# A change to a kernel

A Trainium2 kernel in raw Bass. Each change is traced through the code before it is run; then its result is given, and at the end why.

## The inputs

From the reference program:

~~~python
D_MODEL = 2048
BATCH = 1
SEQ = 256
DEPTH = 1
CHUNK = 64
EPS = 1e-6
A_HEADS = 8
A_DK = 128
A_DV = 128
A_CONV = 4
A_QK = A_HEADS * A_DK
A_V = A_HEADS * A_DV
B_HEADS = 4
B_DK = 128
B_DV = 256
B_GATE_RANK = 16
B_GATE_NORM = 16.0
B_QK = B_HEADS * B_DK
B_V = B_HEADS * B_DV
N_GROUPS = 4
EXP_PER_GROUP = 8
N_EXPERTS = N_GROUPS * EXP_PER_GROUP
TOPK_IN_GROUP = 2
D_FF_EXPERT = 512
ROW_BLOCK = 128
IN_SPLITS = (A_QK, A_QK, A_V, A_V, A_HEADS, A_HEADS,
             B_QK, B_QK, B_V, B_V, B_GATE_RANK, D_MODEL, D_MODEL)
IN_COLS = 2 * A_QK + 2 * A_V + 2 * A_HEADS + 2 * B_QK + 2 * B_V + B_GATE_RANK + 2 * D_MODEL
kernel_name = "hybrid_gdn_gla_hiermoe_block"
_drawn_inputs = setup_inputs
def setup_inputs(seed: int = 0) -> dict:
    key = jax.random.key(seed)
    ks = jax.random.split(key, 24)
    L, D = DEPTH, D_MODEL
    nrm = jax.random.normal
    dt = jnp.exp(jax.random.uniform(ks[4], (L, A_HEADS)) * (jnp.log(0.1) - jnp.log(0.001)) + jnp.log(0.001))
    return {
        "x": nrm(ks[0], (BATCH, SEQ, D), jnp.float32),
        "norm_mix": 1.0 + 0.01 * nrm(ks[1], (L, D)),
        "w_in": nrm(ks[2], (L, D, IN_COLS)) * D ** -0.5,
        "conv_a": nrm(ks[3], (L, A_CONV, 2 * A_QK + A_V)) * A_CONV ** -0.5,
        "a_log": jnp.log(jax.random.uniform(ks[5], (L, A_HEADS), minval=1.0, maxval=16.0)),
        "dt_bias": dt + jnp.log(-jnp.expm1(-dt)),
        "a_norm": 1.0 + 0.01 * nrm(ks[6], (L, A_DV)),
        "w_gk2": nrm(ks[7], (L, B_GATE_RANK, B_QK)) * B_GATE_RANK ** -0.5,
        "b_gk": 0.1 * nrm(ks[8], (L, B_QK)),
        "b_norm": 1.0 + 0.01 * nrm(ks[9], (L, B_DV)),
        "w_oa": nrm(ks[10], (L, A_V, D)) * A_V ** -0.5,
        "w_ob": nrm(ks[11], (L, B_V, D)) * B_V ** -0.5,
        "w_out": nrm(ks[12], (L, D, D)) * D ** -0.5,
        "norm_ffn": 1.0 + 0.01 * nrm(ks[13], (L, D)),
        "w_rg": nrm(ks[14], (L, D, N_GROUPS)) * D ** -0.5,
        "b_rg": 0.01 * nrm(ks[15], (L, N_GROUPS)),
        "w_re": nrm(ks[16], (L, D, N_GROUPS, EXP_PER_GROUP)) * D ** -0.5,
        "b_re": 0.01 * nrm(ks[17], (L, N_GROUPS, EXP_PER_GROUP)),
        "w1": nrm(ks[18], (L, N_EXPERTS, D, D_FF_EXPERT)) * D ** -0.5,
        "w3": nrm(ks[19], (L, N_EXPERTS, D, D_FF_EXPERT)) * D ** -0.5,
        "w2": nrm(ks[20], (L, N_EXPERTS, D_FF_EXPERT, D)) * D_FF_EXPERT ** -0.5,
        "norm_final": 1.0 + 0.01 * nrm(ks[21], (D,)),
    }
def setup_inputs(seed=0):
    import zlib
    import numpy as np
    out = dict(_drawn_inputs(seed))
    spreads = {}
    factors = {'norm_mix': 3.005,
     'a_norm': 8.0,
     'b_norm': 4.419,
     'norm_ffn': 3.853,
     'b_rg': 64.0,
     'b_re': 39.336,
     'norm_final': 30.522}
    for name, (base, spread) in spreads.items():
        noise = np.random.default_rng([zlib.crc32(name.encode()), seed]).standard_normal(out[name].shape)
        drawn = base * np.exp(spread * noise) if base else spread * noise
        out[name] = __import__('jax').numpy.asarray(drawn.astype(out[name].dtype))
    for name, factor in factors.items():
        out[name] = (out[name] * factor).astype(out[name].dtype)
    return out
~~~

## The kernel

This version passes the check below. Parts that the changes do not touch are left out, as marked.

~~~python
from contextlib import ExitStack
import concourse.bass as bass
from concourse import mybir
F32 = mybir.dt.float32
F32R = mybir.dt.float32r
I32 = mybir.dt.int32
ALU = mybir.AluOpType
ACT = mybir.ActivationFunctionType
AX = mybir.AxisListType
P = 128
D = 2048
SEQ = 256
NM = SEQ // P
KT = D // P
CB = 512
NC = D // CB
HT = KT // 2
# ... lines 18 to 24 stand in the diff
B_HEADS, B_DK, B_DV, RANK = 4, 128, 256, 16
GATE_NORM = 16.0
GH = 4
NG = A_HEADS // GH
GU = GH * NM
QSCALE = float(A_D) ** -0.5
# ... lines 31 to 44 left out
NE = GROUPS * EPG
FF = 512
FT = FF // P
CAP = 64
PAIRS = NE // 2
# ... lines 50 to 52 left out
BLOCKS = ([("gla", i, C_BQ + CB * i) for i in range(6)]
          + [("gdn0", i, c) for i, c in enumerate((C_AQ, C_AK, C_AV, C_AZ))]
          + [("gdn1", i, c + CB) for i, c in enumerate((C_AQ, C_AK, C_AV))]
          + [("gateB", i, C_MB + CB * i) for i in range(PRE)]
          + [("gdn1", 3, C_AZ + CB)]
          + [("gateA", i, C_MA + CB * i) for i in range(NC)])
RING_A = 3
NSPLIT = 2
RING_M = 16
MS = CT * CB
# ... lines 63 to 68 stand in the diff
             + [f"{w}{b}" for b in LEVELS[1:-1] for w in ("Y", "dU", "dT")]
             + ["Y64", "dU64", "wT", "u0", "S", "v1", "oi", "o", "oaT"])
STEPS = GLA_STEPS + [f"{s}.{g}" for g in range(NG) for s in GDN_STEPS]
FIRST_BLOCKS = 2
SPAN_BLOCKS = [7, 4 + PRE, 1 + NC]
# ... lines 74 to 96 left out
def build(nc, x, norm_mix, w_in, conv_a, a_log, dt_bias, a_norm, w_gk2, b_gk, b_norm, w_oa, w_ob, w_out,
          norm_ffn, w_rg, b_rg, w_re, b_re, w1, w3, w2, norm_final, y):
    x_v = x[0].rearrange("(m p) d -> p m d", p=P)
    y_v = y[0].rearrange("(m p) d -> p m d", p=P)
    win_v = w_in[0].rearrange("(p k) n -> p k n", k=KT)
    wout_v = w_out[0].rearrange("(k p) n -> p k n", p=P)
    woa_v = w_oa[0].rearrange("(k p) n -> p k n", p=P)
    wob_v = w_ob[0].rearrange("(k p) n -> p k n", p=P)
# ... lines 105 to 111 stand in the diff
            if name not in semaphores:
                semaphores[name] = ctx.enter_context(nc.semaphore(name))
            return semaphores[name]
        FREE = 53200
        ARENA = nc.sbuf_base + (-nc.sbuf_base) % 32
        arena = ctx.enter_context(nc.sbuf_tensor("arena", [P, FREE], F32))
        rounds_i = ctx.enter_context(nc.sbuf_tensor("rounds_i", [P, 2], I32))
        def cut(at, size):
            return arena[:, at:at + size], at + size
        def split_tensor(name, at, size):
            t = nc.alloc_sbuf_tensor_at(name, [P, size], F32R, offset=ARENA + 4 * at)
            return t[:, :]
# ... lines 124 to 127 left out
        OAB = H1 + KT * SEQ
        oaT_f, at = cut(OAB, A_HEADS * SEQ)
        obT_f, at = cut(at, A_HEADS * SEQ)
# ... lines 131 to 135 left out
        ringA, at = cut(RA, RING_A * CHUNK)
# ... lines 137 to 145 left out
        ringM = [arena[:, a:a + MS] for a in slot_at]
        consts = at
        x1 = arena[:, OAB:OAB + NM * D].rearrange("p (m d) -> p m d", m=NM)
        at = consts
        ident, at = cut(at, P)
        upT, at = cut(at, P)
        ones, at = cut(at, P)
        iota, at = cut(at, CAP)
# ... lines 154 to 157 left out
        wsm, at = cut(at, KT * (GROUPS + NE))
        cw, at = cut(at, 3 * A_HEADS * TAPS)
        zs, at = cut(at, NM * NSM)
        nmix, at = cut(at, KT)
        nffn, at = cut(at, KT)
        anorm, at = cut(at, 1)
        bnorm, at = cut(at, 2)
        bgk, at = cut(at, B_HEADS)
        alog, at = cut(at, A_HEADS)
        dtb, at = cut(at, A_HEADS)
        half16 = NM * A_HEADS
        beta, at = cut(at, half16)
        gdec, at = cut(at, half16)
        xa, at = cut(at, half16)
        na, at = cut(at, half16)
        gcol, at = cut(at, half16)
        gdif, at = cut(at, half16)
        eg, at = cut(at, half16)
        ekd, at = cut(at, half16)
        bhalf, at = cut(at, half16)
        beg, at = cut(at, half16)
        ss1, at = cut(at, NM)
        rstd, at = cut(at, NM)
        rstdh, at = cut(at, NM)
        ssqk, at = cut(at, 16)
        rqk, at = cut(at, 16)
        rms, at = cut(at, 16)
        rmf, at = cut(at, 16)
        pw, at = cut(at, 16)
        ss2, at = cut(at, NM)
        rstd2, at = cut(at, NM)
        nfft, at = cut(at, KT)
        ssp, at = cut(at, NM * NC)
        brg, at = cut(at, GROUPS)
        bre, at = cut(at, NE)
# ... lines 193 to 196 left out
        at = RM
        Z1_AT = at
        Z1, at = cut(at, 6 * NM * CB)
# ... lines 200 to 221 left out
        def zsl(which, i):
# ... lines 223 to 226 left out
            base = {"gla": Z1, "gdn0": Z0, "gdn1": Z1}[which]
            return base[:, i * NM * CB:(i + 1) * NM * CB].rearrange("p (m n) -> p m n", m=NM)
        at = RM + EARLY_SLOTS * MS
        x1c = []
        for i in range(2):
            t, at = cut(at, CT * SEQ)
            x1c.append(t.rearrange("p (k t) -> p k t", k=CT))
        sqs, at = cut(at, CB)
        assert at <= RA, (at, RA)
        h2, _ = cut(H1, NM * D)
        h2 = h2.rearrange("p (m k c) -> p m k c", m=NM, k=KT)
        at = SPLIT0
        xeT = []
# ... lines 240 to 252 stand in the diff
        Mt, at = cut(at, NM * NE)
        assert at <= consts, (at, consts)
# ... lines 255 to 271 stand in the diff
        tb = arena[:, MRG:MRG + NM * CB].rearrange("p (m n) -> p m n", m=NM)
        tyb = arena[:, MRG + 1024:MRG + 2048].rearrange("p (m n) -> p m n", m=NM)
        psum = ctx.enter_context(nc.psum_tensor("psum", [P, 8 * CB], F32))
        def bank(i, n=CB):
            return psum[:, i * CB:i * CB + n]
        def pair(step):
            return psum[:, (4 + 2 * (STEPS.index(step) % 2)) * CB:(4 + 2 * (STEPS.index(step) % 2)) * CB + 2 * CB]
        def drained(step):
            base, _, g = step.partition(".")
            g = int(g or 0)
            if base[0] == "Y" and base != "Y1":
# ... lines 283 to 296 left out
        def wait(eng, what):
            eng.wait_ge(sem(what[0]), what[1])
# ... lines 299 to 313 left out
        class Splitter:
# ... lines 315 to 329 left out
            def before(self, step, most=CHUNKS):
                i = STEPS.index(step)
                end, last = chunks_before(i), chunks_before(i - 1) if i else 0
# ... lines 333 to 339 left out
        def _(sp):
            sp.dma_start(xs0[:, 0, :], x_v[:, 0, :]).then_inc(sem("x_in0"), 16)
            sp.dma_start(nmix, norm_mix[0].rearrange("(p k) -> p k", k=KT)).then_inc(sem("nmix_in"), 16)
            sp.dma_start(xs0[:, 1, :], x_v[:, 1, :]).then_inc(sem("x_in1"), 16)
            def load(x, src):
                if x >= RING_A:
                    sp.wait_ge(sem("w_lo"), x - RING_A + 1)
# ... lines 347 to 362 left out
            for c in range(NC):
                if c == 1:
                    wait(sp, ("o_lo", 2))
                    for m in range(NM):
                        sp.dma_start(x1[:, m, :], x_v[:, m, :]).then_inc(sem("x_back"), 16)
# ... lines 368 to 371 left out
            def load_pair(pair, n, u, lo, hi, first=False):
                for j in range(lo, hi):
                    part, e = divmod(j, 2)
                    v, q = ((w1_v, w3_v, w2_v)[part // 4], part % 4)
                    slot = (PER_PAIR * u + j) % RING_M
                    if not first:
                        sp.wait_ge(sem("slotM_free"), n * PER_PAIR + (PER_PAIR * u + j + 1))
                    sp.dma_start(ringM[slot], v[bass.ds(pair * 2 + e, 1), :, q * MS:(q + 1) * MS]
                                 .rearrange("a p n -> (a p) n")).then_inc(sem(f"slotM{slot // 2}"), 16)
            wait(sp, ("mT", NC))
            load_pair(0, 0, 0, 0, EARLY_SLOTS, first=True)
            wait(sp, ("w_lo", CHUNKS))
            load_pair(0, 0, 0, EARLY_SLOTS, EARLY_SLOTS + RING_A, first=True)
            wait(sp, ("chunk", CHUNKS))
            load_pair(0, 0, 0, EARLY_SLOTS + RING_A, RING_M - 1, first=True)
            wait(sp, ("ss2", 1))
            wait(sp, ("logits", NC))
            load_pair(0, 0, 0, RING_M - 1, RING_M, first=True)
            wait(sp, ("rounds_ready", 1))
# ... lines 391 to 419 stand in the diff
            def link(ins):
                links[0] += 1
                ins.then_inc(sem("pool_link"), 1)
                pool.wait_ge(sem("pool_link"), links[0])
            nc.gpsimd.memset(ident, 0.0)
            nc.gpsimd.memset(ones, 1.0)
            nc.gpsimd.memset(pw, -0.5)
            link(nc.gpsimd.memset(upT, 1.0))
            nc.gpsimd.affine_select(out=ident, in_=ident, compare_op=ALU.not_equal, fill=1.0, base=0,
                                    pattern=[[-1, P]], channel_multiplier=1).then_inc(sem("ident"), 1)
            link(nc.gpsimd.affine_select(out=upT, in_=upT, compare_op=ALU.is_ge, fill=0.0, base=0,
                                         pattern=[[1, P]], channel_multiplier=-1))
            def small(dst, src, name):
                pool.dma_start(dst, src, allow_slow_non_contiguous=True).then_inc(sem(name), 16)
# ... lines 434 to 446 left out
            def masks(upper):
# ... lines 448 to 450 left out
                for part in range(2):
                    for b in LEVELS:
                        mb = P // (2 * b)
                        if upper:
                            base, st = ((-1000, [[-2 * b, mb], [1000, 2], [0, b]]) if part == 0
                                        else (b - 1, [[2 * b, mb], [0, 2], [0, b]]))
                        else:
                            base, st = ((-b, [[-2 * b, mb], [-1000, 2], [0, b]]) if part == 0
# ... lines 459 to 474 left out
            nc.gpsimd.tensor_tensor(rmf[:, 0:8], rms[:, 0:8], pw[:, 0:8], ALU.pow).then_inc(sem("b_rf"), 1)
            wait(pool, ("attn", len(LEVELS)))
            masks(upper=False)
            for g in range(NG):
# ... lines 479 to 501 left out
                nc.gpsimd.tensor_tensor(rqk, ssqk, pw, ALU.pow).then_inc(sem("rqk"), 1)
# ... lines 503 to 536 left out
            wait(pool, ("ss2", 1))
            link(nc.gpsimd.tensor_scalar(ss2, ss2, 1.0 / D, EPS, ALU.mult, ALU.add))
            nc.gpsimd.tensor_tensor(rstd2, ss2, pw[:, 0:NM], ALU.pow).then_inc(sem("rstd2"), 1)
            wait(pool, ("rounds_ready", 1))
            rounds = pool.value_load(rounds_i[0:1, 0:1], min_val=1, max_val=SEQ // CAP)
# ... lines 542 to 544 left out
            with pool.Fori(0, rounds) as r:
                with pool.Fori(0, PAIRS) as p:
                    n = r * PAIRS + p
                    pool.wait_ge(sem("gath"), n * 4 + 4)
                    pool.wait_ge(sem("combT"), n + 1)
                    for m in range(NM):
                        i = nc.gpsimd.tensor_tensor(
                            s4[:, m], io, pos[:, bass.ds(m * NE + 2 * p, 2)].unsqueeze(2).to_broadcast([P, 2, CAP]),
                            ALU.subtract)
                    pool.drain()
                    nc.gpsimd.tensor_scalar(sel, sel, 0.0, None, ALU.is_equal).then_inc(sem("sel"), 1)
                    pool.wait_ge(sem("sel"), n + 1)
                    for m in range(NM):
                        i = nc.gpsimd.tensor_tensor(
                            g4[:, m], s4[:, m],
                            Wt[:, bass.ds(m * NE + 2 * p, 2)].unsqueeze(2).to_broadcast([P, 2, CAP]), ALU.mult)
                    i.then_inc(sem("selg"), 1)
# ... lines 562 to 578 stand in the diff
                act.wait_ge(sem(f"raw{x % RING_A}"), 16 * (x // RING_A + 1))
                if x >= NSPLIT:
                    act.wait_ge(sem("chunk"), x - NSPLIT + 1)
                nc.scalar.activation(w_hi[x % NSPLIT], ringA[:, x % RING_A, :], ACT.Copy).then_inc(sem("w_hi"), 1)
            def evac(b):
# ... lines 584 to 592 left out
                for m in range(NM):
                    if which in ("gateA", "gateB"):
                        j = nc.scalar.activation(dst[:, m, :], bank(2 * (b % 2) + m), ACT.Tanh,
                                                 scale=rstdh[:, m:m + 1])
                    else:
                        j = nc.scalar.activation(dst[:, m, :], bank(2 * (b % 2) + m), ACT.Copy,
                                                 scale=rstd[:, m:m + 1])
# ... lines 600 to 603 left out
            for m in range(NM):
                act.wait_ge(sem(f"x_in{m}"), 16)
                nc.scalar.activation(Z1[:, m * D:(m + 1) * D], xs0[:, m, :], ACT.Square,
                                     accum_out=ss1[:, m:m + 1]).then_inc(sem("ss1"), 1)
            sp_ = Splitter(high, evac)
            act.wait_ge(sem("nmix_in"), 16)
            for i in range(8):
                act.wait_ge(sem("xTp"), i + 1)
                for k in range(2):
                    j = nc.scalar.activation(hTh[:, 2 * i + k, :], bank(i)[:, k * SEQ:(k + 1) * SEQ], ACT.Copy,
                                             scale=nmix[:, 2 * i + k:2 * i + k + 1])
# ... lines 615 to 627 left out
            nc.scalar.activation(mh(beta), zs3[:, :, 0:A_HEADS], ACT.Tanh, scale=0.5).then_inc(sem("tbeta"), 1)
# ... lines 629 to 648 left out
            nc.scalar.activation(T_["bqT"], pair("bqT"), ACT.Copy, scale=QSCALE).then_inc(sem("bqT"), 1)
            for i, b in enumerate(LEVELS):
# ... lines 651 to 655 left out
                nc.scalar.activation(T_["bE"], T_["bE"], ACT.Exp, scale=1.0 / GATE_NORM).then_inc(sem("bE"), 1)
# ... lines 657 to 660 left out
            nc.scalar.activation(T_["bE"], T_["bE"], ACT.Exp, scale=1.0 / GATE_NORM).then_inc(sem("bE"), 1)
            result("kd")
            nc.scalar.activation(T_["kdtok"], pair("kd")[:, 0:512], ACT.Copy).then_inc(sem("kdtok"), 1)
            result("bS")
            nc.scalar.activation(T_["bS"], pair("bS"), ACT.Copy).then_inc(sem("bS"), 1)
            bg = Z1[:, 4 * 1024:6 * 1024]
            nc.scalar.activation(T_["bth"], bg, ACT.Tanh, scale=0.5).then_inc(sem("bth"), 1)
# ... lines 668 to 674 left out
            nc.scalar.activation(T_["bkT"], T_["bo"][:, 1024:2048], ACT.Square).then_inc(sem("b_sq"), 1)
            for g in range(NG):
# ... lines 677 to 683 left out
                for i, w in ((0, "zqT"), (2, "zvT")):
                    result(w + s)
                    nc.scalar.activation(zg[i][:, :, TAPS - 1:], pair(w + s).rearrange("p (h t) -> p h t", h=GH),
                                         ACT.Copy).then_inc(sem(w), 1)
# ... lines 688 to 690 left out
                for i in range(3):
                    for h in range(GH):
                        j = nc.scalar.activation(c[i].rearrange("p (h t) -> p h t", h=GH)[:, h, :],
                                                 zg[i][:, h, 0:SEQ], ACT.Copy,
                                                 scale=cwv[:, i, g * GH + h, 0:1])
                    j.then_inc(sem("tap0"), 1)
                for i in range(3):
                    sp_.before("ssq" + s, most=2 if i else 3)
                    act.wait_ge(sem("conv"), 3 * g + i + 1)
                    nc.scalar.activation(T_[f"zT{i}"][:, 0:1024], c[i], ACT.Tanh, scale=0.5).then_inc(sem("tconv"), 1)
                wait(act, ("Dn", g + 1))
                nc.scalar.activation(T_["Dm"], T_["Dm"], ACT.Exp, scale=-1.0).then_inc(sem("expD"), 1)
                wait(act, ("DTn", g + 1))
                nc.scalar.activation(T_["DT"], T_["DT"], ACT.Exp).then_inc(sem("expDT"), 1)
                for i in range(2):
                    act.wait_ge(sem("silu"), 3 * g + i + 1)
                    nc.scalar.activation(T_[f"zT{i}"][:, 0:1024], c[i], ACT.Square).then_inc(sem("sq"), 1)
                result("khT" + s)
                nc.scalar.activation(T_["zT1"][:, 0:1024], pair("khT" + s), ACT.Copy).then_inc(sem("khT"), 1)
                for i, b in enumerate(LEVELS[1:]):
                    result(f"Y{b}" + s)
                    nc.scalar.activation(T_["Y"], pair(f"Y{b}" + s), ACT.Copy).then_inc(sem("Y"), 1)
# ... lines 713 to 718 left out
                nc.scalar.activation(T_["T"][:, 0:512], pair("u0" + s)[:, 0:512], ACT.Copy).then_inc(sem("u0"), 1)
                result("S" + s)
                nc.scalar.activation(T_["aS"], pair("S" + s)[:, 0:512], ACT.Copy).then_inc(sem("a_S"), 1)
                result("v1" + s)
                nc.scalar.activation(T_["T"][:, 512:1024], pair("v1" + s)[:, 0:512], ACT.Copy).then_inc(sem("v1"), 1)
                nc.scalar.activation(T_["L1"], Zb[:, 3 * 1024:4 * 1024], ACT.Tanh, scale=0.5).then_inc(sem("tz"), 1)
                sp_.before("o" + s)
                wait(act, ("a_o", g + 1))
                nc.scalar.activation(T_["zT1"][:, 0:1024], T_["Y"], ACT.Square).then_inc(sem("a_sq"), 1)
# ... lines 728 to 730 left out
            for i, o in enumerate((oaT_f, obT_f)):
                nc.scalar.activation(o_hi[i], o, ACT.Copy).then_inc(sem("o_hi"), 1)
            def high_columns(j):
                c = MERGE[j][0]
                act.wait_ge(sem("mTp"), j + 1)
                nc.scalar.activation(hTh[:, CT * c:CT * (c + 1), :].rearrange("p k t -> p (k t)"),
                                     psum[:, 6 * CB:8 * CB], ACT.Copy, scale=0.5).then_inc(sem("mTh"), 1)
# ... lines 738 to 751 left out
            for c in range(NC):
                sp_.follow(min(CH_MERGE + BCH * (c + 1) + 1, CHUNKS))
                act.wait_ge(sem("x1"), 2 * (c + 1))
                for m in range(NM):
                    if c or m:
                        act.wait_ge(sem("sq2"), NM * c + m)
                    nc.scalar.activation(sqs, x1[:, m, c * CB:(c + 1) * CB], ACT.Square,
                                         accum_out=ssp[:, m * NC + c:m * NC + c + 1]).then_inc(sem("sq2"), 1)
                wait(act, ("x1Tp", c + 1))
                nc.scalar.activation(x1c[c % 2].rearrange("p k t -> p (k t)"), psum[:, 4 * CB:6 * CB], ACT.Copy)\
                    .then_inc(sem("x1T"), 1)
            wait(act, ("rstd2", 1))
            for m in range(NM):
                nc.scalar.activation(h2[:, m], x1[:, m, :].rearrange("p (c k) -> p k c", k=KT), ACT.Copy,
                                     scale=rstd2[:, m:m + 1]).then_inc(sem("h2"), 1)
            wait(act, ("r_d", 1))
            nc.scalar.activation(rt["ed"], rt["d"], ACT.Exp).then_inc(sem("r_exp"), 1)
            wait(act, ("r_dm", 1))
            nc.scalar.activation(rt["e2"], rt["dm"], ACT.Exp).then_inc(sem("r_exp"), 1)
            wait(act, ("rounds_ready", 1))
# ... lines 772 to 827 stand in the diff
            def link(ins):
                links[0] += 1
                ins.then_inc(sem("dve_link"), 1)
                dve.wait_ge(sem("dve_link"), links[0])
            tt = nc.vector.tensor_tensor
            ts = nc.vector.tensor_scalar
            stt = nc.vector.scalar_tensor_tensor
            def low(x):
                dve.wait_ge(sem("w_hi"), x + 1)
                tt(w_lo[x % NSPLIT], ringA[:, x % RING_A, :], w_hi[x % NSPLIT].bitcast(F32), ALU.subtract)\
# ... lines 838 to 856 left out
            stt(na, xa, -1.0, xa, ALU.mult, ALU.min).then_inc(sem("na"), 1)
# ... lines 858 to 867 left out
            tt(gdif, pair("gc")[:, half16:2 * half16], gcol, ALU.subtract).then_inc(sem("gcol"), 1)
# ... lines 869 to 873 left out
            tt(b4, pair("gkT").rearrange("p (h t) -> p h t", h=B_HEADS),
               bgk.unsqueeze(2).to_broadcast([P, B_HEADS, SEQ]), ALU.add).then_inc(sem("gkx"), 1)
            dve.wait_ge(sem("gkx"), 1)
            stt(T_["bE"], T_["bT"], -1.0, T_["bT"], ALU.mult, ALU.min).then_inc(sem("gkn"), 1)
# ... lines 878 to 893 left out
            def add_level(i):
# ... lines 895 to 899 left out
                tt(T_["attn"], T_["attn"], T_["btmp"], ALU.add).then_inc(sem("attn"), 1)
                dve.wait_ge(sem("attn"), i + 1)
            for i, b in enumerate(LEVELS):
# ... lines 903 to 911 left out
                tt(eup, bup, ref, ALU.subtract).then_inc(sem("bdist"), 1)
# ... lines 913 to 942 left out
            ts(rms[:, 0:8], rms[:, 0:8], 1.0 / B_DV, EPS, ALU.mult, ALU.add).then_inc(sem("b_ms"), 1)
# ... lines 944 to 952 left out
            for i in range(2):
                result(f"obT{i}")
                for hf in range(2):
                    src = pair(f"obT{i}").rearrange("p (h f t) -> p h f t", h=2, f=2)[:, :, hf, :]
# ... lines 957 to 959 left out
            for g in range(NG):
# ... lines 961 to 983 left out
                for w in range(3):
                    dve.wait_ge(sem("tap0"), 3 * g + w + 1)
                    c4 = c[w].rearrange("p (h t) -> p h t", h=GH)
                    for k in range(1, TAPS):
                        if k < 3:
                            sp_.before("ssq" + s, most=1)
                        for h in range(GH):
                            wk = cwv[:, w, g * GH + h, k:k + 1]
                            src = zg[w][:, h, k:k + SEQ]
# ... lines 993 to 1000 left out
                ts(ssqk, pair("ssq" + s)[:, 0:16], 4 * EPS, None, ALU.add).then_inc(sem("ssqk"), 1)
                wait(dve, ("rqk", g + 1))
                result("ktok" + s)
                tt(units(T_["zT0"][:, 0:1024]), units(pair("ktok" + s)),
                   rqk[:, 8:16].unsqueeze(2).to_broadcast([P, GU, P]), ALU.mult).then_inc(sem("ktok"), 1)
# ... lines 1006 to 1016 left out
                stt(units(T_["U"]), units(pair("Y1" + s)), -1.0, idb, ALU.mult, ALU.add).then_inc(sem("U"), 1)
                stt(units(T_["T"]), units(T_["gB"]), -1.0, idb, ALU.mult, ALU.add).then_inc(sem("T"), 1)
                for i, b in enumerate(LEVELS[1:]):
# ... lines 1020 to 1023 left out
                    tt(T_["U"], T_["U"], pair(f"dU{b}" + s), ALU.subtract).then_inc(sem("U"), 1)
                    if b != 64:
                        dve.wait_ge(sem("T"), 6 * g + i + 1)
                        tt(T_["T"], T_["T"], pair(f"dT{b}" + s), ALU.subtract).then_inc(sem("T"), 1)
                    sp_.rest()
                result("oi" + s)
                tt(units(T_["inter"], GH), units(pair("oi" + s)[:, 0:512], GH),
                   mh(eg)[:, 1, hs_g].unsqueeze(2).to_broadcast([P, GH, P]), ALU.mult).then_inc(sem("inter"), 1)
# ... lines 1032 to 1039 left out
                nc.vector.reduce_sum(rms[:, 0:8], units(T_["zT1"][:, 0:1024]), axis=AX.X).then_inc(sem("a_ms"), 1)
# ... lines 1041 to 1051 left out
            for i, o in enumerate((oaT_f, obT_f)):
                dve.wait_ge(sem("o_hi"), i + 1)
                tt(o_lo[i], o, o_hi[i].bitcast(F32), ALU.subtract).then_inc(sem("o_lo"), 1)
            def low_columns(j):
                c = MERGE[j][0]
                dve.wait_ge(sem("mTh"), j + 1)
                stt(hTl[:, CT * c:CT * (c + 1), :].rearrange("p k t -> p (k t)"), psum[:, 6 * CB:8 * CB], 0.5,
                    hTh[:, CT * c:CT * (c + 1), :].rearrange("p k t -> p (k t)").bitcast(F32), ALU.mult,
                    ALU.subtract).then_inc(sem("mT"), 1)
            for j, (c, a_at, b_at, end) in enumerate(MERGE):
# ... lines 1062 to 1070 left out
                dve.wait_ge(sem("chunk"), end)
# ... lines 1072 to 1081 left out
                tt(gateA[:, :, cs], gateA[:, :, cs], tyb, ALU.add).then_inc(sem("merged"), 1)
# ... lines 1083 to 1087 left out
            for c in range(NC):
# ... lines 1089 to 1091 left out
                for m in range(NM):
                    if c == 0 and m == 0:
                        dve.wait_ge(sem("x_back"), 16 * NM)
                    tt(x1[:, m, cs], bank(2 * (c % 2) + m), x1[:, m, cs], ALU.add).then_inc(sem("x1"), 1)
            dve.wait_ge(sem("sq2"), NM * NC)
            nc.vector.reduce_sum(ss2, ssp.rearrange("p (m c) -> p m c", m=NM), axis=AX.X).then_inc(sem("ss2"), 1)
            dve.wait_ge(sem("small_in"), SMALL)
            dve.wait_ge(sem("logits"), NC)
# ... lines 1100 to 1111 left out
            wait(dve, ("rstd2", 1))
# ... lines 1113 to 1117 left out
            tt(m_(rt["d"]), m_(rt["lg"]), spread(rt["gm"], GROUPS), ALU.subtract).then_inc(sem("r_d"), 1)
# ... lines 1119 to 1133 left out
            tt(rt["dm"], rt["m2"], rt["m1"], ALU.subtract).then_inc(sem("r_dm"), 1)
# ... lines 1135 to 1151 left out
            tt(mge(Wt), m_(rt["ws"]).unsqueeze(2).to_broadcast([P, NM, GROUPS, EPG]), fg4, ALU.mult)
# ... lines 1153 to 1155 left out
            link(ts(pos, pos, 1.0, None, ALU.subtract))
            link(nc.vector.reduce_max(rt["mx"], bank(2, NE), axis=AX.X))
            ts(rt["c1"], rt["mx"], float(CAP), None, ALU.is_gt)
            ts(rt["c2"], rt["mx"], float(2 * CAP), None, ALU.is_gt)
            link(ts(rt["c3"], rt["mx"], float(3 * CAP), 1.0, ALU.is_gt, ALU.add))
            link(tt(rt["c1"], rt["c1"], rt["c2"], ALU.add))
# ... lines 1162 to 1175 stand in the diff
                dve.wait_ge(sem("hs"), n + 1)
# ... lines 1177 to 1208 stand in the diff
            def done(step, ins):
                ins.then_inc(sem(full(step)[0]), 1)
            def open_pair(step):
                i = STEPS.index(step)
                if i >= 2:
                    wait(pe, drained(STEPS[i - 2]))
            def chunk(x, m_banks, lhs, k0, start, stop):
                pe.wait_ge(sem("w_lo"), x + 1)
                wh, wl = w_hi[x % NSPLIT], w_lo[x % NSPLIT]
                for m in range(NM):
                    for k in range(CT):
                        cs, ms = slice(k * CB, (k + 1) * CB), slice(m * P, (m + 1) * P)
# ... lines 1221 to 1233 left out
            pe.wait_ge(sem("ident"), 1)
# ... lines 1235 to 1342 left out
            for j in range(2):
                st = f"obT{j}"
                open_pair(st)
                for h in range(2):
                    for f in range(2):
                        for n in range(NM):
                            src = T_["bo"][:, n * 1024 + (2 * j + h) * B_DV + f * P:][:, 0:P]
# ... lines 1350 to 1471 left out
            def transpose_x1(c):
                pe.wait_ge(sem("x1"), 2 * (c + 1))
                if c:
                    wait(pe, ("x1T", c))
                else:
                    wait(pe, ("gyb", NC))
# ... lines 1478 to 1490 left out
            for c in range(NC):
                if c >= 2:
                    pe.wait_ge(sem("x1"), 2 * (c - 1))
                elif c == 1:
                    pe.wait_ge(sem("gya"), NC)
                else:
                    pe.wait_ge(sem("tb"), NC - PRE)
# ... lines 1498 to 1517 left out
            mm(bank(2, NE), ones, Mt[:, NE:2 * NE], start=False, stop=True).then_inc(sem("ranks"), 1)
            wait(pe, ("rounds_ready", 1))
            wait(pe, ("h2", 2))
            pe.sem_inc(sem("slotM_free"), RING_M)
            pe.sem_inc(sem("gath"), 4)
            pe.sem_inc(sem("combT"), 1)
            pe.sem_inc(sem("xadd"), 8)
            more_rounds = pe.value_load(rounds_i[0:1, 1:2], min_val=0, max_val=SEQ // CAP - 1)
            def gather(n, b, first=False):
                if not first or b >= 2:
                    pe.wait_ge(sem("xe"), n * 4 + (b - 1))
                for k in range(4):
                    for m in range(NM):
                        i = mm(bank(2 + b % 2)[:, k * P:(k + 1) * P], h2[:, m, 4 * b + k, :],
                               sel[:, m * P:(m + 1) * P], start=(m == 0), stop=(m == NM - 1))
                i.then_inc(sem("gath"), 1)
# ... lines 1534 to 1566 stand in the diff
                    pe.wait_ge(sem(f"slotM{at % RING_M // 2}"), it * 96 + 32 * (at // RING_M + 1))
                    return [ringM[at % RING_M + e] for e in range(2)]
                pe.wait_ge(sem("xe"), n * 4 + 4)
                for w in range(2):
                    if w:
                        pe.wait_ge(sem("comb"), n + 1)
                    for q in range(4):
                        src = arrived(8 * w + 2 * q)
# ... lines 1575 to 1579 left out
                        i.then_inc(sem("slotM_free"), 2)
                if more:
                    pe.wait_ge(sem("sel"), n + 2)
                    gather(n + 1, 0)
                pe.wait_ge(sem("hid"), n + 1)
                for t in range(FT):
                    i = tr(bank(0)[:, t * P:(t + 1) * P], hid[:, t::FT], ident)
                i.then_inc(sem("actT"), 1)
                if more:
                    weights_in(n + 1)
# ... lines 1590 to 1597 stand in the diff
                        for e in range(2):
                            i = mm(bank(4 + k)[e * CAP:(e + 1) * CAP, :],
                                   aT[:, t * P + e * CAP:t * P + (e + 1) * CAP], src[e][:, k * CB:(k + 1) * CB],
                                   start=(t == 0), stop=(t == FT - 1))
# ... lines 1602 to 1618 stand in the diff
            weights_in(0)
            with pe.Fori(0, more_rounds * (PAIRS // UNROLL) + (PAIRS // UNROLL - 1)) as i:
                for u in range(UNROLL):
                    expert_pair(i * UNROLL + u, i, u, True)
            end = more_rounds * (PAIRS // UNROLL) + (PAIRS // UNROLL - 1)
            expert_pair(more_rounds * PAIRS + (PAIRS - 2), end, 0, True)
            expert_pair(more_rounds * PAIRS + (PAIRS - 1), end, 1, False)
_INS = ["x", "norm_mix", "w_in", "conv_a", "a_log", "dt_bias", "a_norm", "w_gk2", "b_gk", "b_norm", "w_oa", "w_ob",
        "w_out", "norm_ffn", "w_rg", "b_rg", "w_re", "b_re", "w1", "w3", "w2", "norm_final"]
def kernel(**inputs):
# ... lines 1629 to 1634 left out
    for name in _INS:
        a = _np.ascontiguousarray(inputs[name])
        arrays[f"in_{name}"] = a
        args.append(nc.dram_tensor(f"in_{name}", a.shape, _mybir.dt.from_np(a.dtype), kind="ExternalInput").ap())
    args.append(nc.dram_tensor("out_y", (1, SEQ, D), _mybir.dt.float32, kind="ExternalOutput").ap())
# ... lines 1640 to 1642 left out
~~~

## The check

Each version is built for the chip and then run in the instruction-level simulator with its race detector on. The run must end, and the outputs must be finite and agree with the reference within bounds. A version can fail by a data race, a semaphore race, a deadlock, NaN or inf, wrong values, a read of memory that it has not written, or a refusal by the build. The simulator fills memory that was never written with NaN and refuses most reads of bytes that still belong to an earlier tile.

## Change 1, to the kernel above

~~~diff
--- before.py
+++ after.py
@@ -18,7 +18,6 @@
 SLOT = HT * CB
 CT = 4
 CHUNK = CT * CB
-HALF = D // 2
 BCH = KT // CT
 EPS = 1e-6
 A_HEADS, A_D, TAPS = 8, 128, 4
@@ -63,6 +62,7 @@
 PER_PAIR = 24
 UNROLL = 2
 EARLY_SLOTS = 10
+COMB_BANK = [4, 4, 6, 4]
 GLA_STEPS = (["small", "cw", "smallT", "blrT", "gc", "gkT", "bqT", "bkT", "lv_eye"]
              + [f"lv{b}" for b in LEVELS] + ["kd", "bS", "bo0", "bo1", "obT0", "obT1"])
 GDN_STEPS = (["zqT", "zkT", "zvT", "gcb", "ssq", "ktok", "vtok", "khT", "A", "PT", "Y1"]
@@ -105,7 +105,6 @@
     w1_v = w1[0].rearrange("e (p k) f -> e p (k f)", k=KT)
     w3_v = w3[0].rearrange("e (p k) f -> e p (k f)", k=KT)
     w2_v = w2[0].rearrange("e (p t) n -> e p (t n)", t=FT)
-    w2_h = w2[0].rearrange("e (p t) n -> e p t n", t=FT)
     with ExitStack() as ctx:
         semaphores = {}
         def sem(name):
@@ -240,13 +239,17 @@
         for i in range(2):
             t, at = cut(at, KT * P)
             xeT.append(t.rearrange("p (k s) -> p k s", k=KT))
-        Ysb, at = cut(at, D)
+        y_hi, y_lo = [], []
+        for i in range(2):
+            y_hi.append(split_tensor(f"y_hi{i}", at, CB))
+            y_lo.append(split_tensor(f"y_lo{i}", at + CB, CB))
+            at += 2 * CB
         aT, at = cut(at, FT * P)
         hid, at = cut(at, FF)
         comb = []
         for i in range(2):
-            t, at = cut(at, SEQ)
-            comb.append(t)
+            comb.append(split_tensor(f"comb{i}", at, SEQ))
+            at += SEQ
         sel, at = cut(at, NM * P)
         pos, at = cut(at, NM * NE)
         Wt, at = cut(at, NM * NE)
@@ -255,17 +258,15 @@
         selg, at = cut(RM + (EARLY_SLOTS + 1) * MS, NM * P)
         assert at <= RA, (at, RA)
         nfin, junk = ringM[0], arena[:, slot_at[1]:slot_at[3]]
-        xn = ringM[3].rearrange("p (m n) -> p m n", m=NM)
         at = MASKS
         rt = {}
         for n, s in [("lg", 8), ("le", 64), ("gm", 2), ("d", 8), ("ed", 8), ("den", 2), ("pt", 2), ("eq", 16),
                      ("cum", 16), ("fg", 8), ("pr", 64), ("ls", 16), ("m1", 2), ("d1", 16), ("f1", 16), ("ls2", 16),
                      ("m2", 2), ("d2", 16), ("f2", 16), ("dm", 2), ("e2", 2), ("s2", 2), ("r2", 2), ("w1", 2),
                      ("w2", 2), ("fs", 16), ("ws", 16), ("wa", 16), ("mx", 1), ("c1", 1), ("c2", 1), ("c3", 1),
-                     ("rf", 1), ("ssq4", NM * (NC + 1))]:
+                     ("rf", 1), ("gate", 2)]:
             rt[n], at = cut(at, s)
         assert at <= MASKS + len(LEVELS) * P, at
-        ssq4 = rt["ssq4"].rearrange("p (m c) -> p m c", m=NM)
         o_hi = [split_tensor(f"o{b}_hi", TEMPS + 4096 * i, 2048) for i, b in enumerate("ab")]
         o_lo = [split_tensor(f"o{b}_lo", TEMPS + 4096 * i + 2048, 2048) for i, b in enumerate("ab")]
         MRG = TEMPS + 8192
@@ -391,29 +392,16 @@
             rounds = sp.value_load(rounds_i[0:1, 0:1], min_val=1, max_val=SEQ // CAP)
             load_pair(0, 0, 0, RING_M, PER_PAIR)
             load_pair(1, 0, 1, 0, PER_PAIR)
-            more_rounds = sp.value_load(rounds_i[0:1, 1:2], min_val=0, max_val=SEQ // CAP - 1)
-            end = more_rounds * (PAIRS // UNROLL) + (PAIRS // UNROLL - 1)
-            with sp.Fori(1, end) as i:
+            with sp.Fori(1, rounds * (PAIRS // UNROLL)) as i:
                 with sp.Fori(i & (PAIRS // UNROLL - 1), (i & (PAIRS // UNROLL - 1)) + 1) as p:
                     for u in range(UNROLL):
                         load_pair(p * UNROLL + u, i * UNROLL, u, 0, PER_PAIR)
-            load_pair(PAIRS - 2, more_rounds * PAIRS + (PAIRS - 2), 0, 0, PER_PAIR)
-            load_pair(PAIRS - 1, more_rounds * PAIRS + (PAIRS - 2), 1, 0, 2 * RING_M - PER_PAIR + 8)
-            for j in range(16, PER_PAIR):
-                piece, e = divmod(j - 16, 2)
-                slot = (PER_PAIR + j) % RING_M
-                sp.wait_ge(sem("slotM_free"), more_rounds * (PAIRS * PER_PAIR) + ((PAIRS - 1) * PER_PAIR + j + 1))
-                sp.dma_start(ringM[slot].rearrange("p (t n) -> p t n", t=2),
-                             w2_h[2 * (PAIRS - 1) + e, :, 2 * (piece % 2):2 * (piece % 2) + 2,
-                                  (piece // 2) * HALF:(piece // 2 + 1) * HALF]).then_inc(sem(f"slotM{slot // 2}"), 16)
-            sp.wait_ge(sem("slotM_free"), more_rounds * (PAIRS * PER_PAIR) + (PAIRS * PER_PAIR + RING_M - 8))
+            sp.wait_ge(sem("slotM_free"), rounds * (PER_PAIR * PAIRS) + (2 * RING_M - PER_PAIR))
             sp.dma_start(nfin, norm_final.partition_broadcast(P)).then_inc(sem("nfin_in"), 16)
             for m in range(NM):
-                for h, name in enumerate(("y_lo", "y_hi")):
-                    wait(sp, (name, m + 1))
-                    sp.dma_start(y_v[:, m, h * HALF:(h + 1) * HALF], x1[:, m, h * HALF:(h + 1) * HALF])\
-                        .then_inc(sem("y_out"), 16)
-            sp.wait_ge(sem("y_out"), 32 * NM)
+                wait(sp, ("y_ready", m + 1))
+                sp.dma_start(y_v[:, m, :], x1[:, m, :]).then_inc(sem("y_out"), 16)
+            sp.wait_ge(sem("y_out"), 16 * NM)
         @block.gpsimd
         def _(pool):
             links = [0]
@@ -562,17 +550,9 @@
                 pool.drain()
                 nc.gpsimd.tensor_scalar(pos, pos, float(-CAP), None, ALU.add)
                 pool.drain()
-            more_rounds = pool.value_load(rounds_i[0:1, 1:2], min_val=0, max_val=SEQ // CAP - 1)
-            more_rounds = pool.value_load(rounds_i[0:1, 1:2], min_val=0, max_val=SEQ // CAP - 1)
-            pool.wait_ge(sem("nfin_in"), 16)
-            for m in range(NM):
-                pool.wait_ge(sem("xadd"), more_rounds * (8 * PAIRS) + (8 * PAIRS + m + 1))
-                nc.gpsimd.tensor_tensor(xn[:, m, 0:CB], x1[:, m, 0:CB], nfin[:, 0:CB], ALU.mult)\
-                    .then_inc(sem("xn_pool"), 1)
-            for m in range(NM):
-                pool.wait_ge(sem("ss4"), m + 1)
-                nc.gpsimd.tensor_tensor(rstd2[:, m:m + 1], ss2[:, m:m + 1], pw[:, 0:1], ALU.pow)\
-                    .then_inc(sem("rstd3"), 1)
+            wait(pool, ("ss4", 1))
+            link(nc.gpsimd.tensor_scalar(ss2, ss2, 1.0 / D, EPS, ALU.mult, ALU.add))
+            nc.gpsimd.tensor_tensor(rstd2, ss2, pw[:, 0:NM], ALU.pow).then_inc(sem("rstd3"), 1)
         @block.scalar
         def _(act):
             def high(x):
@@ -772,56 +752,37 @@
             more_rounds = act.value_load(rounds_i[0:1, 1:2], min_val=0, max_val=SEQ // CAP - 1)
             def weights_out(n, u):
                 act.wait_ge(sem("combT"), n + 2)
-                nc.scalar.activation(comb[u], bank(1, SEQ), ACT.Copy).then_inc(sem("comb"), 1)
-            def gate_and_transpose(n):
+                nc.scalar.activation(comb[u], bank(1, SEQ), ACT.Copy)
+                nc.scalar.activation(rt["gate"][:, u:u + 1], bank(1)[:, SEQ:SEQ + 1], ACT.Copy)\
+                    .then_inc(sem("comb"), 1)
+            def expert_pair(n, u, more):
                 act.wait_ge(sem("slotM_free"), n * PER_PAIR + RING_M + 8)
                 nc.scalar.activation(hid, bank(0), ACT.Tanh, scale=0.5).then_inc(sem("hth"), 1)
                 act.wait_ge(sem("actT"), n + 1)
                 nc.scalar.activation(aT, bank(0), ACT.Copy).then_inc(sem("aT"), 1)
-            def expert_pair(n, u):
-                gate_and_transpose(n)
-                weights_out(n + 1, 1 - u)
+                if more:
+                    weights_out(n + 1, 1 - u)
                 for k in range(NC):
                     if k < NC - 1:
                         act.wait_ge(sem("down"), n * (NC - 1) + k + 1)
                     else:
                         act.wait_ge(sem("slotM_free"), n * PER_PAIR + (RING_M + PER_PAIR))
-                    nc.scalar.activation(Ysb[:, k * CB:(k + 1) * CB], bank(4 + k), ACT.Copy).then_inc(sem("yev"), 1)
+                    if k >= 2:
+                        act.wait_ge(sem("cmb"), n * 8 + 2 * k - 2)
+                    nc.scalar.activation(y_hi[k % 2], bank(4 + k), ACT.Copy, scale=rt["gate"][:, u:u + 1])\
+                        .then_inc(sem("yev"), 1)
             weights_out(0, 0)
             with act.Fori(0, more_rounds * (PAIRS // UNROLL) + (PAIRS // UNROLL - 1)) as i:
                 for u in range(UNROLL):
-                    expert_pair(i * UNROLL + u, u)
-            expert_pair(more_rounds * PAIRS + (PAIRS - 2), 0)
-            last = more_rounds * PAIRS + (PAIRS - 1)
-            gate_and_transpose(last)
-            def squares(k, m):
-                act.wait_ge(sem("xadd"), last * 8 + (8 + 2 * k + m + 1))
-                nc.scalar.activation(junk[:, (2 * k + m) * CB:(2 * k + m + 1) * CB], x1[:, m, k * CB:(k + 1) * CB],
-                                     ACT.Square, scale=float(D) ** -0.5,
-                                     accum_out=ssq4[:, m, k:k + 1]).then_inc(sem("ss3"), 1)
-            def evict(k):
-                if k % 2 == 0:
-                    act.wait_ge(sem("down"), last * (NC - 1) + k // 2 + 1)
-                else:
-                    act.wait_ge(sem("slotM_free"), last * PER_PAIR + (RING_M + 16 + 4 * (k // 2 + 1)))
-                nc.scalar.activation(Ysb[:, k * CB:(k + 1) * CB], bank(4 + k), ACT.Copy).then_inc(sem("yev"), 1)
-            evict(0)
-            evict(1)
-            squares(0, 0)
-            squares(0, 1)
-            evict(2)
-            squares(1, 0)
-            evict(3)
-            squares(1, 1)
-            for k in range(2, NC):
+                    expert_pair(i * UNROLL + u, u, True)
+            expert_pair(more_rounds * PAIRS + (PAIRS - 2), 0, True)
+            expert_pair(more_rounds * PAIRS + (PAIRS - 1), 1, False)
+            for k in range(NC):
                 for m in range(NM):
-                    squares(k, m)
-            act.wait_ge(sem("xn_pool"), NM)
-            act.wait_ge(sem("xn_dve"), NM)
-            for m in range(NM):
-                act.wait_ge(sem("rstd3"), m + 1)
-                nc.scalar.activation(x1[:, m, 0:HALF], xn[:, m], ACT.Copy, scale=rstd2[:, m:m + 1])\
-                    .then_inc(sem("y_lo"), 1)
+                    act.wait_ge(sem("xadd"), more_rounds * (8 * PAIRS) + (8 * PAIRS + 2 * k + m + 1))
+                    nc.scalar.activation(junk[:, (2 * k + m) * CB:(2 * k + m + 1) * CB], x1[:, m, k * CB:(k + 1) * CB],
+                                         ACT.Square, accum_out=ssp[:, m * NC + k:m * NC + k + 1])\
+                        .then_inc(sem("ss3"), 1)
         @block.vector
         def _(dve):
             links = [0]
@@ -1162,14 +1123,11 @@
             stt(rounds_i[:, 1:2], rt["c3"], -1.0, rt["c1"], ALU.add, ALU.add)
             tt(rounds_i[:, 0:1], rt["c1"], rt["c3"], ALU.add).then_inc(sem("rounds_ready"), 1)
             dve.wait_ge(sem("rounds_ready"), 1)
-            nc.vector.memset(ssq4[:, :, NC:NC + 1], EPS)
             more_rounds = dve.value_load(rounds_i[0:1, 1:2], min_val=0, max_val=SEQ // CAP - 1)
-            def gathered(n, u):
-                for b in range(4):
-                    dve.wait_ge(sem("gath"), n * 4 + (b + 5))
-                    tt(xeT[u][:, 4 * b:4 * b + 4, :], bank(2 + b % 2).rearrange("p (k s) -> p k s", k=4),
-                       nffn[:, 4 * b:4 * b + 4].unsqueeze(2).to_broadcast([P, 4, P]), ALU.mult)\
-                        .then_inc(sem("xe"), 1)
+            def gathered(n, u, b):
+                dve.wait_ge(sem("gath"), n * 4 + (b + 5))
+                tt(xeT[u][:, 4 * b:4 * b + 4, :], bank(2 + b % 2).rearrange("p (k s) -> p k s", k=4),
+                   nffn[:, 4 * b:4 * b + 4].unsqueeze(2).to_broadcast([P, 4, P]), ALU.mult).then_inc(sem("xe"), 1)
             def expert_pair(n, u, more):
                 dve.wait_ge(sem("hth"), n + 1)
                 stt(hid, hid, 1.0, bank(0), ALU.add, ALU.mult).then_inc(sem("hs"), 1)
@@ -1177,32 +1135,36 @@
                 dve.wait_ge(sem("slotM_free"), n * PER_PAIR + 2 * RING_M)
                 tt(hid, hid, bank(1), ALU.mult).then_inc(sem("hid"), 1)
                 if more:
-                    gathered(n + 1, 1 - u)
-                base = 4 if more else 0
+                    for b in range(3):
+                        gathered(n + 1, 1 - u, b)
+                def low_part(k):
+                    dve.wait_ge(sem("yev"), n * NC + k + 1)
+                    stt(y_lo[k % 2], bank(4 + k), rt["gate"][:, u:u + 1], y_hi[k % 2].bitcast(F32), ALU.mult,
+                        ALU.subtract).then_inc(sem("ylo"), 1)
+                low_part(0)
+                low_part(1)
                 for k in range(NC):
-                    if k == 2 and not more:
-                        dve.wait_ge(sem("nfin_in"), 16)
-                        for m in range(NM):
-                            dve.wait_ge(sem("xadd"), n * 8 + (8 + NM + m + 1))
-                            tt(xn[:, m, CB:HALF], x1[:, m, CB:HALF], nfin[:, CB:HALF], ALU.mult)\
-                                .then_inc(sem("xn_dve"), 1)
                     for m in range(NM):
                         dve.wait_ge(sem("cmb"), n * 8 + (2 * k + m + 1))
-                        tt(x1[:, m, k * CB:(k + 1) * CB], x1[:, m, k * CB:(k + 1) * CB],
-                           bank(base + (2 * k + m) % 4), ALU.add).then_inc(sem("xadd"), 1)
-            gathered(0, 0)
+                        tt(x1[:, m, k * CB:(k + 1) * CB], x1[:, m, k * CB:(k + 1) * CB], bank(COMB_BANK[k] + m),
+                           ALU.add).then_inc(sem("xadd"), 1)
+                    if k < 2:
+                        low_part(k + 2)
+                    if more and k == 1:
+                        gathered(n + 1, 1 - u, 3)
+            for b in range(4):
+                gathered(0, 0, b)
             with dve.Fori(0, more_rounds * (PAIRS // UNROLL) + (PAIRS // UNROLL - 1)) as i:
                 for u in range(UNROLL):
                     expert_pair(i * UNROLL + u, u, True)
             expert_pair(more_rounds * PAIRS + (PAIRS - 2), 0, True)
             expert_pair(more_rounds * PAIRS + (PAIRS - 1), 1, False)
+            dve.wait_ge(sem("ss3"), NM * NC)
+            nc.vector.reduce_sum(ss2, ssp.rearrange("p (m c) -> p m c", m=NM), axis=AX.X).then_inc(sem("ss4"), 1)
+            dve.wait_ge(sem("nfin_in"), 16)
+            wait(dve, ("rstd3", 1))
             for m in range(NM):
-                dve.wait_ge(sem("ss3"), NM * NC - 1 + m)
-                nc.vector.reduce_sum(ss2[:, m:m + 1], ssq4[:, m], axis=AX.X).then_inc(sem("ss4"), 1)
-            for m in range(NM):
-                wait(dve, ("rstd3", m + 1))
-                stt(x1[:, m, HALF:D], x1[:, m, HALF:D], rstd2[:, m:m + 1], nfin[:, HALF:D], ALU.mult, ALU.mult)\
-                    .then_inc(sem("y_hi"), 1)
+                stt(x1[:, m, :], x1[:, m, :], rstd2[:, m:m + 1], nfin, ALU.mult, ALU.mult).then_inc(sem("y_ready"), 1)
         @block.tensor
         def _(pe):
             mm, tr = nc.tensor.matmul, nc.tensor.transpose
@@ -1534,33 +1496,11 @@
             def weights_in(n):
                 pe.wait_ge(sem("selg"), n + 1)
                 for m in range(NM):
-                    i = tr(bank(1)[:, m * P:(m + 1) * P], selg[:, m * P:(m + 1) * P], ident)
+                    tr(bank(1)[:, m * P:(m + 1) * P], sel[:, m * P:(m + 1) * P], ident)
+                for m in range(NM):
+                    i = mm(bank(1)[:, SEQ:SEQ + 1], selg[:, m * P:(m + 1) * P], ones[:, 0:1], start=(m == 0),
+                           stop=(m == NM - 1))
                 i.then_inc(sem("combT"), 1)
-            def last_down(n, u, arrived):
-                def combine(k):
-                    pe.wait_ge(sem("yev"), n * NC + (k + 1))
-                    for m in range(NM):
-                        j = 2 * k + m
-                        if j >= 4:
-                            pe.wait_ge(sem("xadd"), n * 8 + (j + 5))
-                        mm(bank(j % 4), comb[u][:, m * P:(m + 1) * P], Ysb[:, k * CB:(k + 1) * CB], start=True,
-                           stop=True).then_inc(sem("cmb"), 1)
-                for piece in range(4):
-                    src = arrived(16 + 2 * piece)
-                    half, tp = divmod(piece, 2)
-                    for k in range(2):
-                        for t in range(2):
-                            for e in range(2):
-                                i = mm(bank(4 + 2 * half + k)[e * CAP:(e + 1) * CAP, :],
-                                       aT[:, (2 * tp + t) * P + e * CAP:(2 * tp + t) * P + (e + 1) * CAP],
-                                       src[e][:, t * HALF + k * CB:t * HALF + (k + 1) * CB],
-                                       start=(tp == 0 and t == 0), stop=(tp == 1 and t == 1))
-                        if tp == 1 and k == 0:
-                            i.then_inc(sem("down"), 1)
-                    i.then_inc(sem("slotM_free"), 2)
-                    if piece:
-                        combine(piece - 1)
-                combine(NC - 1)
             def expert_pair(n, it, u, more):
                 def arrived(j):
                     at = PER_PAIR * u + j
@@ -1590,8 +1530,6 @@
                     gather(n + 1, 1)
                 pe.wait_ge(sem("aT"), n + 1)
                 pe.wait_ge(sem("xadd"), n * 8 + 8)
-                if not more:
-                    return last_down(n, u, arrived)
                 for t in range(FT):
                     src = arrived(16 + 2 * t)
                     for k in range(NC):
@@ -1602,17 +1540,19 @@
                         if t == FT - 1 and k < NC - 1:
                             i.then_inc(sem("down"), 1)
                     i.then_inc(sem("slotM_free"), 2)
-                for b in range(2, 4):
-                    gather(n + 1, b)
                 for k in range(NC):
+                    if more and k % 2 == 0:
+                        gather(n + 1, 2 + k // 2)
+                    pe.wait_ge(sem("ylo"), n * NC + 2 * (k // 2 + 1))
                     for m in range(NM):
-                        j = 2 * k + m
-                        if j < 4:
-                            pe.wait_ge(sem("yev"), n * NC + (j + 1))
-                        else:
-                            pe.wait_ge(sem("xadd"), n * 8 + (j + 5))
-                        mm(bank(4 + j % 4), comb[u][:, m * P:(m + 1) * P], Ysb[:, k * CB:(k + 1) * CB], start=True,
-                           stop=True).then_inc(sem("cmb"), 1)
+                        if k == 1:
+                            pe.wait_ge(sem("xadd"), n * 8 + (8 + m + 1))
+                        elif k == 3:
+                            pe.wait_ge(sem("xadd"), n * 8 + (8 + 2 + m + 1))
+                        ms = slice(m * P, (m + 1) * P)
+                        mm(bank(COMB_BANK[k] + m), comb[u][:, ms], y_hi[k % 2], start=True, stop=False)
+                        mm(bank(COMB_BANK[k] + m), comb[u][:, ms], y_lo[k % 2], start=False, stop=True)\
+                            .then_inc(sem("cmb"), 1)
             pe.wait_ge(sem("sel"), 1)
             for b in range(4):
                 gather(0, b, first=True)
~~~

### Trace

**Step 1. The hunks, in order.**
- HALF goes.
- COMB_BANK = [4, 4, 6, 4] comes.
- w2_h goes.
- Ysb (2048 columns) becomes y_hi0/1 and y_lo0/1 (4 × 512, F32R); comb0/1 become F32R, same size.
- xn and ssq4 go; rt["gate"], 2 columns, comes.
- SP: the pair loop runs to rounds * 8, the split last pair goes, the output is one DMA per m on y_ready.
- Pool: the early nfin products go; ss4 → ss2 → rstd2 stays, as one step.
- ACT: weights_out also copies gate; y_hi is evicted with scale gate; squares come after the last pair.
- DVE: gathered takes b; low_part writes y_lo; adds read bank(COMB_BANK[k] + m); the tail is one reduce and two stt.
- PE: weights_in transposes sel and sums selg into column 256 of bank 1; last_down goes; combine is two F32R matmuls.

**Step 2. Space and names.** y takes 2·(512+512) = 2048 columns, exactly Ysb's D. comb is 2·256 as before. gate needs 2 where ssq4 had 2·5 = 10. No region grows. No printed line of the new version uses HALF, w2_h, xn, ssq4 or Ysb; unprinted lines cannot be checked. SP no longer needs more_rounds, and `rounds` is loaded just above its loop.

**Step 3. The arithmetic.** Previously selg (selection times weight) was transposed into the combine. Now `tr(bank(1)..., sel...)` gives 0/1 and gate[slot] = Σ over tokens of selg[token, slot]. Does sel mark unrouted tokens, which selg's zero weight used to hide? `gather` already multiplies h2 by this same sel, so a stray 1 would have mixed another token into the expert's input. The value of pos for unrouted tokens is set in left-out lines, but the gather contract needs at most one token per slot. Each slot then has one token, gate is its weight, and an empty slot gets gate 0. The algebra agrees.

**Step 4. Bank 1 written-bits.** Two transposes fill columns 0–255, then `start=(m == 0)` on column 256 clears the bank's bits. The Trainium skill's PSUM page says first_mm clears bits, not data, over the 2 KiB bank; columns 0–255 are never accumulated into afterwards, so they stay. The m = 1 matmul finds column 256's bit set and adds. combT is on the last matmul; MATMULs complete in program order.

**Step 5. sel and selg reuse.** Pool trip n waits gath n*4+4 and combT n+1. With initial increments 4 and 1, that means gathers and weights_in through n−1 are complete. weights_in now reads sel too, and combT covers that read. PE waits selg n+1, which follows sel.

**Step 6. comb and gate on ACT.** `.then_inc(sem("comb"), 1)` sits on the gate copy, after the comb copy in a strict FIFO queue. Could y_hi read gate stale, the hazard of a just-written [P,1] scale? For pair n, PE waits comb n+1 before the w3 half, frees slots after it, and ACT waits slotM_free n*24+24 before the tanh. slotM_free starts at 16 and the 16 w1/w3 slots bring it to n*24+32, so 24 alone could look like only w1. The wait printed is `n * PER_PAIR + RING_M + 8`, which is n*24+24: only w1 is covered there. Is the chain then broken? The next ACT wait, actT n+1, needs hid, and DVE's hid waits slotM_free n*24+32, after w3. That covers comb and gate before any y_hi of pair n. DVE's gate read follows yev.

Overwrite: weights_out(n+1, 1−u) writes the column pair n−1 used. ACT has passed actT n+1, which needs DVE's hid n+1, after low_part of n−1. comb[1−u]'s combines precede actT on PE. Ordered.

**Step 7. y buffers, n = 0.** ACT k=0,1 wait down 1,2. low_part(0), (1) wait yev 1, 2. PE's k=0 waits ylo 2. ACT k=2 waits cmb 2, both k=0 combines, before replacing y_hi[0]; k=3 waits cmb 4. DVE's low_part(2) comes after its cmb 1, 2 waits, so y_lo[0] is free too. At pair 1, y_hi[0] waits down 4, issued after pair 0's k=3 combine on PE. A middle pair n=7 shifts by 7·4 and 7·8 alike. cmb is incremented only by the stop matmul, eight per pair. The buffers hold.

**Step 8. Banks 4–7.**
- k=0 writes 4, 5: ylo n*4+2 proves y banks 4 and 5 read by ACT and DVE.
- k=1 writes 4, 5: xadd n*8+8+m+1 proves the k=0 add of that bank (initial 8).
- k=2 writes 6, 7: ylo n*4+4.
- k=3 writes 4, 5: xadd n*8+10+m+1 proves the k=1 add.
- The next down waits xadd (n+1)*8+8, all eight adds.

ACT and DVE read the same bank only in yev order. No two engines meet in a bank unordered.

**Step 9. A cycle?** DVE: gathered b=0,1,2, low 0, low 1, adds k=0, low 2, adds k=1, low 3, gathered 3, adds k=2,3. PE: gather 0, gather 1, down, gather 2, combine 0, 1, gather 3, combine 2, 3. gathered(2) needs gather 2, which needs xe (n+1)*4+1 only. PE combine 1 needs the k=0 adds, ahead of low 2. low 3 needs yev 4, ACT needs cmb 4, from combine 1: available. Could PE stop at gather 3 with DVE held in low 3? gather 3 needs xe (n+1)*4+2, already given. PE then waits ylo n*4+4, given by low 3 before DVE asks for gather 3. The next pair's xe n*4+4 comes from gathered 3, which asks for nothing later. The last pair drops the gathers, and with them weights_in and weights_out. No cycle appears.

**Step 10. Weight ring.** For i ≥ 1, `load_pair(p * UNROLL + u, i * UNROLL, u, ...)` waits slotM_free ≥ ordinal+1, so ordinal−16 is freed. With rounds=1, i runs 1..7, pairs 2..15; with rounds=2, i=8 gives p=0. nfin waits rounds*384+8: 384 is a multiple of 16, so at least slots 0–7 of the last sixteen are freed, slot 0 among them. junk in slots 1–2 is written after the last pair's xadd.

**Step 11. The tail.** ACT waits xadd more*128+128+2k+m+1; the last pair ends at more*128+136. Right. ssp gets unscaled sums, Pool applies 1/D and EPS with a link, then pow. DVE waits ss3 8, then nfin_in and rstd3 before the stt; squares have finished reading x1. y_out reaches 32 = 16·NM.

**Step 12. Operand legality.** stt takes one PSUM input, an SBUF scalar and SBUF y_hi, all from partition 0. Combine operands are both F32R, N = 512, one bank. The N=1 fp32 matmul breaks no printed rule. y_hi + y_lo restores nearly fp32 precision, and 0/1 comb is exact.

**Step 13. Weighing.** No fault was found. The riskiest new access is y_hi/y_lo reuse with COMB_BANK's return to 4 and 5, closed by `act.wait_ge(sem("cmb"), n * 8 + 2 * k - 2)` and the xadd waits at k = 1 and 3. The remaining doubt lies in unprinted lines. The forecast is a pass.

Verdict before the run: it passes the check (chance of passing: 88 in 100).

### Result

The version passed the check. It also gave the right result on a Trainium2 chip.

## Why change 1 passed

A near version failed with a data race:

~~~text
PsumBankConflict: PSUM bank conflict (core 0): PE WRITE(psum) and the earlier Activation READ(psum) both use PSUM bank 5, partitions 0-31, and nothing orders them: the earlier instruction is Activation instruction #308 and engine PE is only synchronized with Activation instructions through #307.
Prior Instruction I-1689 : ACT Activation wait:S[down]>=R[Activation_tmp_1686] out=[dt.float32r@y_hi1_57_set:[[512, 128], [1, 512]]] in=[dt.float32@psum_set+2560:[[4096, 128], [1, 512]], 0, dt.float32@arena_set+50515:[[53200, 128], [1, 1]], 0] func=ActivationFunctionType.Copy  update:S[yev]++1
[cut]
~~~

From that version to this one:

~~~diff
--- before.py
+++ after.py
@@ -1544,5 +1544,5 @@
                     if more and k % 2 == 0:
                         gather(n + 1, 2 + k // 2)
-                    pe.wait_ge(sem("ylo"), n * NC + (k + 1))
+                    pe.wait_ge(sem("ylo"), n * NC + 2 * (k // 2 + 1))
                     for m in range(NM):
                         if k == 1:
~~~

The easiest break is that the combine overwrites the down banks while they are still being read. ACT (`y_hi`) and DVE (`low_part`) read banks 4 to 7 one bank per `k`. Combine `k` instead writes two banks, `COMB_BANK[k] + m`: 4 and 5 for k=0, 6 and 7 for k=2.

`pe.wait_ge(sem("ylo"), n * NC + 2 * (k // 2 + 1))` asks for n\*4+2 before banks 4 and 5, and n\*4+4 before 6 and 7. Each `low_part(k)` waits for `yev` of its own `k`, so `ylo` covers both readers.

The near version asked for `n * NC + (k + 1)`. At k=0 that is n\*4+1, which proves only bank 4 drained, yet m=1 writes bank 5. The message names this pair: Activation #308, output `y_hi1`, input `psum_set+2560` (2560/512 = bank 5), wait on `down`, so k=1. PE was synchronized only through #307, likely the k=0 eviction. At k=2 the same wait gives n\*4+3, leaving bank 7 open; not run.

The deciding rule is the Trainium skill's PSUM page: two engines on one bank and quadrant must be ordered. The simulator's message enforces it. The page says hardware raises an error and readers mostly get wrong data; the near version on a chip is not run.

The trace in hindsight. The forecast was right. Step 8 decided it: "k=0 writes 4, 5: ylo n\*4+2 proves y banks 4 and 5 read by ACT and DVE", with n\*4+4 for 6 and 7. Those are the values the near version lacked at k=0 and k=2.

Step 13 names `cmb` and the `xadd` waits as the closing lines, while the near run shows the `ylo` wait is the delicate one; step 8 had closed it.

Step 3 rested on left-out lines for `pos`, and step 12 took the N=1 matmul and the split's precision without a cited rule. The pass and the correct chip result settle these for the tested inputs. Later rounds of the ring in step 10 are settled only if those inputs need them.

To carry over. When one step of a loop writes two PSUM banks that other engines drain one per step, check that its wait counts the drain of the last bank it writes, not of the bank with its own index.
